# A change to a kernel

A Trainium2 kernel in raw Bass. Each change is traced through the code before it is run; then its result is given, and at the end why.

## The inputs

From the reference program:

~~~python
D_MODEL = 1024
BATCH = 1
SEQ = 128
DEPTH = 2
DEC_BATCH = 1
DEC_SEQ = 256
PAST_LEN = 128
GRID_W = 64
N_EVEN = (DEPTH + 1) // 2
N_ODD = DEPTH // 2
EPS = 1e-6
GN_EPS = 64e-5
ROPE_BASE = 10000.0
Q_BLOCK = 128
H_A = 4
DK_A = 64
DV_A = 128
ALPHA_RANK = 16
GATE_NORM = 16.0
CHUNK = 64
H_B = 8
N_B = 64
W_LORA = 64
A_LORA = 64
G_LORA = 128
H_C = 8
Q_RANK = 256
KV_RANK = 128
NOPE_C = 64
ROPE_C = 32
DV_C = 64
H_D = 4
DH_D = 64
DV_D = 128
N_EXPERTS = 16
N_GROUPS = 4
EXPERTS_PER_GROUP = N_EXPERTS // N_GROUPS
TOP_K = 2
D_FF_EXPERT = 512
MIX_WIDTH = H_A * DV_A + H_B * N_B
EVEN_SPLITS = (H_A * DK_A, H_A * DK_A, H_A * DV_A, H_A * DV_A, 2 * ALPHA_RANK,
               H_B * N_B, H_B * N_B, H_B * N_B, 2 * W_LORA, 2 * A_LORA, G_LORA)
ODD_SPLITS = (Q_RANK, KV_RANK, ROPE_C, H_D * 2 * DH_D, H_D * 2 * DH_D, H_D * DV_D)
EVEN_COLS = sum(EVEN_SPLITS)
ODD_COLS = sum(ODD_SPLITS)
kernel_name = 'hybrid_diffusion_prefix_trunk_step'
~~~

The reference program's inputs, by name, type and shape:

~~~text
x_prompt: float32 [1, 128, 1024]
x_sample: float32 [1, 256, 1024]
state_gla: float32 [1, 1, 2, 4, 64, 128]
state_rwkv: float32 [1, 1, 2, 8, 64, 64]
cache_mla_ckv: float32 [1, 1, 128, 128]
cache_mla_krope: float32 [1, 1, 128, 32]
cache_diff_k: float32 [1, 1, 4, 2, 128, 64]
cache_diff_v: float32 [1, 1, 4, 128, 128]
c: float32 [1, 1024]
c_ctx: float32 [1024]
norm_g: float32 [2, 2, 1024]
w_mod: float32 [2, 1024, 6144]
b_mod: float32 [2, 6144]
ev_w_in: float32 [1, 1024, 3488]
gla_a_up: float32 [1, 2, 16, 256]
gla_a_b: float32 [1, 2, 256]
gla_o_g: float32 [1, 128]
rw_w0: float32 [1, 2, 512]
rw_w2: float32 [1, 2, 64, 512]
rw_a0: float32 [1, 2, 512]
rw_a2: float32 [1, 2, 64, 512]
rw_g2: float32 [1, 128, 512]
rw_kk: float32 [1, 512]
rw_ka: float32 [1, 512]
rw_rk: float32 [1, 8, 64]
rw_gn_g: float32 [1, 512]
rw_gn_b: float32 [1, 512]
ev_w_out: float32 [1, 1024, 1024]
od_w_in: float32 [1, 1024, 1952]
mla_qa_g: float32 [1, 256]
mla_q_up: float32 [1, 256, 768]
mla_kva_g: float32 [1, 128]
mla_kv_up: float32 [1, 128, 1024]
mla_qn_g: float32 [1, 96]
mla_kn_g: float32 [1, 96]
diff_qn_g: float32 [1, 64]
diff_kn_g: float32 [1, 64]
diff_lam: float32 [1, 4, 64]
diff_subln_g: float32 [1, 128]
od_w_out: float32 [1, 1024, 1024]
moe_w_router: float32 [1024, 16]
moe_b_router: float32 [16]
moe_w_gate: float32 [2, 16, 1024, 512]
moe_w_up: float32 [2, 16, 1024, 512]
moe_w_down: float32 [2, 16, 512, 1024]
~~~

## The kernel

This version passes the check below. Parts that the changes do not touch are left out, as marked.

~~~python
import math
from contextlib import ExitStack
import concourse.bass as bass
from concourse import mybir
F32 = mybir.dt.float32
I32 = mybir.dt.int32
ALU = mybir.AluOpType
ACT = mybir.ActivationFunctionType
AX = mybir.AxisListType
P = 128
D = 1024
KD = D // P
# ... lines 13 to 17 left out
NE = 16
FF = 512
KF = FF // P
SLOTS = 3
CHUNK = KD * 512
EWL, EAA, EGL, EAL, EKB, ER, EQ, EK_, EVB, EV, EG, EVEN = 0, 128, 256, 384, 416, 928, 1440, 1696, 1952, 2464, 2976, 3488
# ... lines 24 to 41 left out
GRP = 32
SETS = 3
CAP = SETS * GRP
# ... lines 45 to 71 left out
def build(nc, io, known):
    seen = {}
    count = {"pe": 0, "act": 0, "dve": 0, "pool": 0}
    with ExitStack() as ctx:
        def sb(name, cols, rows=P):
            return ctx.enter_context(nc.sbuf_tensor(name, [rows, cols], F32))
        sems = {}
        def sem(name):
            if name not in sems:
                sems[name] = ctx.enter_context(nc.semaphore(name))
            return sems[name]
# ... lines 83 to 89 left out
        def when(*name):
            engine, value = known.get(name, ("pe", 1)) if known is not None else ("pe", 1)
            if known and name not in known:
                raise KeyError(name)
            return sem(engine), value
        def end(engine, stage):
            seen[("end", engine, stage)] = (engine, count[engine])
        def meet(eng, me, stage, others=("pe", "act", "dve")):
            for e in others:
                if e != me:
                    s, value = when("end", e, stage)
                    if value > 0:
                        eng.wait_ge(s, value)
        PB = ctx.enter_context(nc.psum_tensor("PB", [P, 8, 512], F32))
# ... lines 104 to 107 left out
        ring = sb("ring", SLOTS * CHUNK)
        gate = sb("gate", 2 * 2 * D)
        modT = sb("modT", 2 * 96)
# ... lines 111 to 122 left out
        def C(name, lo=0, n=None):
            s, w = _C[name]
            return cst[:, s + lo:s + (w if n is None else lo + n)]
# ... lines 126 to 130 left out
        mrow = gate[:, 0:D].rearrange("p (b n) -> p b n", b=2)
        scTv = scT[:, :].rearrange("p (k c) -> p k c", c=32)
        zeros = gate[:, D:2 * D]
        modTv = modT[:, :].rearrange("p (l j c) -> p l j c", l=2, c=2)
# ... lines 135 to 145 left out
        E = take(2 * EVEN).rearrange("p (t n) -> p t n", t=2)
# ... lines 147 to 175 left out
        spare = ring[:, 2 * CHUNK:3 * CHUNK]
# ... lines 177 to 211 left out
        slots_x = take(3 * CHUNK)
# ... lines 213 to 220 left out
        mask = small[:, 176:224]
# ... lines 222 to 229 stand in the diff
        def R(rows, name, lo=0, n=None):
# ... lines 231 to 252 stand in the diff
        EARLY = 2
# ... lines 254 to 256 left out
        def loop(S, base, stride, land, land_base, rows, stores):
            return dict(S=S, base=base, k=stride, land=land, land_base=land_base, rows=rows, stores=stores)
# ... lines 259 to 267 left out
        half = NE // 2
        per = [sum(1 for n in stream[:first] if where[n[2]] == m) for m in range(SLOTS)]
        per1 = [sum(1 for n in stream[first:] if where[n[2]] == m) for m in range(SLOTS)]
        for n in stream[first:]:
            landed[n[2]] += 16 * half
        w_land1 = [sem(f"w_landed{m + 3}") for m in range(3)]
        blk = steps("blk")
        x_land = [sem(f"x_landed{b}") for b in range(2)]
        y_st = [sem(f"y_stored{b}") for b in range(2)]
# ... lines 277 to 283 stand in the diff
                                   ([sem(f"ext{l}_x_landed")], 0), ([sem(f"ext{l}_y_stored")], 48)))
# ... lines 285 to 287 left out
        def _(sp):
            owner = [None] * SLOTS
            def load(kind, src, name):
                s = where[name]
# ... lines 292 to 297 stand in the diff
                for m in range(3):
                    sp.wait_ge(*steps_of(L, "gu" if m < 2 else "dn", i, c - L["k"]))
                    sp.dma_start(wslot[b][m], io["w_moe"][l][m][bass.ds(e, 1)].rearrange("e p n -> (e p) n"))\
# ... lines 301 to 316 stand in the diff
                        weights(L, l, i, b, b, i * 2 + b)
                sp.wait_ge(*when("rows", l))
                n_extra = nc.sync.value_load(xtab[0:1, 7:8], min_val=0, max_val=NX)
                with sp.If(n_extra > 0):
                    X = extra_loop[l]
                    sp.wait_ge(*steps_of(L, "gu", None, NE - 1))
                    sp.wait_ge(*steps_of(L, "dn", None, NE - 1))
                    with sp.Fori(0, NX) as i:
                        e = nc.sync.value_load(xtab[0:1, bass.ds(i, 1)], min_val=0, max_val=NE - 1)
                        weights(X, l, i, 0, 0, e)
                        sp.wait_ge(*steps_of(X, "xT_p", i, -1))
                        sp.dma_start(xb[0:CAP, 0, :], Xd[bass.ds(i * CAP + NE * CAP, CAP), :]).then_inc(X["rows"][0][0], 16)
                sp.wait_ge(*when("y_all", l))
            for t in range(TILES):
# ... lines 331 to 337 stand in the diff
            for item in stream[first:]:
                load(*item)
            experts(1)
            for t in range(TILES):
                sp.wait_ge(*when("x_moe", 1, t))
                sp.dma_start(io["y"][t], xv[:, t, :]).then_inc(sem("st_y"), 16)
            sp.wait_ge(sem("st_y"), TILES * 16)
        @block.gpsimd
        def _(pool):
# ... lines 347 to 359 left out
            def late_rows(g):
                meet(pool, "pool", f"units{g}")
# ... lines 362 to 367 left out
            def level_blocks(g, n, q, v, lvl):
# ... lines 369 to 378 left out
                if v == 1:
# ... lines 380 to 382 left out
                    nc.gpsimd.tensor_tensor(XT, bc(C("eye"), 1, 4), XT, ALU.subtract).then_inc(*tick("pool", "XT", *w, 0))
# ... lines 384 to 398 left out
            def prep(g, n, a, name, i):
                pool.wait_ge(*when(name, g, n))
                k = tok[n % 2]
                rows = kkn[:, i, :] if a == 0 else E[:, i, ER:ER + 512]
# ... lines 403 to 435 left out
            def experts(l):
# ... lines 437 to 439 left out
                pool.wait_ge(*when("rows", l))
# ... lines 441 to 448 left out
                with pool.Fori(0, half) as i:
# ... lines 450 to 460 left out
            meet(pool, "pool", "moe0")
# ... lines 462 to 471 left out
            dma(io["new_ckv"], O[:, 0, OCKV:OCKV + 128], "st_cache")
            dma(io["new_krope"], O[:, 0, OKR:OKR + 32], "st_cache")
            for m in range(8):
                dma(io["new_dk"][m // 2, m % 2], O[:, 0, OKD + 64 * m:OKD + 64 * m + 64], "st_cache")
            for h in range(4):
                dma(io["new_dv"][h], O[:, 0, OVD + 128 * h:OVD + 128 * h + 128], "st_cache")
            pool.wait_ge(sem("st_cache"), 14 * 16)
# ... lines 479 to 481 left out
        def _(pe):
            reader = [None] * 8
            def claim(b, *name):
                if reader[b] is not None:
                    pe.wait_ge(*when(*reader[b]))
                reader[b] = name
            def mm(out, lhsT, rhs, start=True, stop=True, **k):
                return nc.tensor.matmul(out, lhsT, rhs, start=start, stop=stop, **k)
            def tp(out, in_, n=P):
                return nc.tensor.transpose(out, in_, ident[0:n, 0:n])
            def chunk_landed(*name):
                pe.wait_ge(w_land[where[name]], landed[name])
                return slot[where[name]]
            def mod_rows(l, n, h, bank):
                w = slot[where[("modr", l, n)]]
                if h == 0:
                    chunk_landed("modr", l, n)
                    claim(bank, "mrow", l, n)
                for j in range(4):
# ... lines 501 to 511 stand in the diff
                    pe.wait_ge(*when("diag", l, s, n))
                    claim(4 + n % 2, "gate", l, s, n)
                    mm(PB[:, 4 + n % 2, :], C("ones"), tokm[:, n, :]).then_inc(*tick("pe", "spread", l, s, n))
# ... lines 515 to 523 left out
            def project(name, tiles, chunks, width, after=None):
                bank = 0
                for n in range(chunks):
                    w = chunk_landed(*name, n)
                    ncol = min(512, width - 512 * n)
                    for i, t in enumerate(tiles):
                        claim(bank % 4, *name, "evac", n, i)
                        for k in range(KD):
                            ins = mm(PB[:, bank % 4, 0:ncol], hTv[:, k, t * P:(t + 1) * P], w[:, k, 0:ncol],
                                     k == 0, k == KD - 1)
                        bank += 1
# ... lines 535 to 538 left out
            def lora_T(g, i):
                pe.wait_ge(*when("lora", g, i))
                claim(6 + i, "loT", g, i)
                for j, (c0, n) in enumerate([(EWL, 128), (EAA, 128), (EGL, 128), (EAL, 32)]):
# ... lines 543 to 550 left out
            def gla_sums(g, n):
                i, d = units[g][n]
                inc, rest = (C("le"), C("gt")) if d == 0 else (C("ge"), C("lt"))
# ... lines 554 to 611 left out
            def prep(g, n, part, banks):
# ... lines 613 to 616 left out
                if part == 0:
                    pe.wait_ge(*when("loT", g, i))
                    for m, (w, bank) in enumerate(((w2, banks[0]), (a2, banks[1]))):
# ... lines 620 to 622 left out
                        mm(PB[:, bank, :], loT[r, i, m, :], w[r, :], False, True).then_inc(*tick("pe", ("zw", "za")[m], *u))
# ... lines 624 to 640 left out
            def gram(g, n):
                for q in range(2):
                    for j in (2 * q, 2 * q + 1):
                        pe.wait_ge(*when("TT", g, n, j))
                    first, low = ((6, 0), (4, 2))[q]
                    for b in range(2):
                        claim(first + b, "G", g, n, q)
                    for jj in range(2):
                        T = TT[:, 2 * q + jj, :, :]
                        for a in range(2):
                            for b in range(2):
                                k = slice(64 * b, 64 * b + 64)
                                ins = both(lambda c, r: mm(PB[r, first + b, 256 * jj + 128 * a:256 * jj + 128 * a + 128],
# ... lines 654 to 663 left out
            def product(bank, at, q, left, right):
                for m in range(4):
                    ins = both(lambda c, r: mm(PB[r, bank, at + 64 * m:at + 64 * m + 64], left[r, 4 * q + m, :],
                                               right[r, 4 * q + m, :]))
                return ins
            def values(i, h):
                return E[:, i, EVB + 64 * h:EVB + 64 * h + 64]
            def masked(h, a, ar):
                at = 256 * (h // 2 % 2) + 128 * a + 64 * ar
                return G4[:, 2 * (h // 4) + h % 2, at:at + 64]
            def levels(g, n, last):
                i, d = units[g][n]
                def between(q):
                    if q == 0:
# ... lines 678 to 680 left out
                        for h in range(8):
                            ins = both(lambda c, r: mm(PB[r, 6, 64 * place(h):64 * place(h) + 64], masked(h, 1, 0)[r, :],
# ... lines 683 to 690 stand in the diff
                        gla_turn(g, n)
# ... lines 692 to 714 left out
            def solve(g, n):
# ... lines 716 to 730 left out
                for h in range(8):
                    both(lambda c, r: mm(PB[64 - 64 * c:128 - 64 * c, 2, 64 * h:64 * h + 64], k[r, 3, 64 * h:64 * h + 64],
                                         values(i, h)[r, :], h == 0, False, skip_group_check=True))
                    both(lambda c, r: mm(PB[r, 3, 64 * h:64 * h + 64], masked(h, 1, 1)[r, :], values(i, h)[r, :], h == 0, False,
# ... lines 735 to 777 left out
            def even_out(g, i, t):
# ... lines 779 to 792 stand in the diff
                for b in range(2):
# ... lines 794 to 797 left out
            def router(l):
# ... lines 799 to 818 left out
                for t in range(TILES + 1):
                    for q in range(t):
                        ins = mm(PB[:, 1, 16 * t:16 * t + 16], M("ones"), mask[:, 16 * q:16 * q + 16], q == 0,
                                 t == TILES and q == t - 1)
# ... lines 823 to 828 stand in the diff
                pe.wait_ge(*steps_of(L, "xT_a", i, c - 1))
# ... lines 830 to 833 left out
            def gate_up(L, i, c, b):
# ... lines 835 to 838 left out
                for m in range(2):
                    pe.wait_ge(*loads_of(L, L["land"][b][m], L["land_base"][b][m], i, c))
                    w = wslot[b][m].rearrange("p (k n) -> p k n", k=KD)
                    for k in range(KD):
                        rows = [xT[:, b, CAP * k + GRP * s:CAP * k + GRP * s + GRP] for s in range(SETS)]
                        for s in range(SETS):
                            mm(PB[GRP * s:GRP * s + GRP, 2 + 2 * m + b, 0:FS], rows[s], w[:, k, 0:FS], k == 0, k == KD - 1)
                        for s in range(SETS):
                            ins = mm(PB[CAP:P, 2 + 2 * m + b, 128 * s:128 * s + 128], rows[s], w[:, k, FS:FF],
# ... lines 848 to 858 left out
            def down(L, i, c, b):
# ... lines 860 to 863 left out
                w = wslot[b][2].rearrange("p (k n) -> p k n", k=KF)
                for h in range(2):
                    for k in range(KF):
                        rows = [hidT[:, b, CAP * k + GRP * s:CAP * k + GRP * s + GRP] for s in range(SETS)]
                        for s in range(SETS):
                            mm(PB[GRP * s:GRP * s + GRP, 6 + h, 0:FS], rows[s], w[:, k, FS * h:FS * h + FS], k == 0, k == KF - 1)
                        for s in range(SETS):
                            ins = mm(PB[CAP:P, 6 + h, 128 * s:128 * s + 128], rows[s],
# ... lines 872 to 874 left out
            def experts(l):
                for b in range(8):
                    if reader[b] is not None:
                        pe.wait_ge(*when(*reader[b]))
                    reader[b] = None
                L = base_loop[l]
# ... lines 881 to 885 left out
                with pe.Fori(0, half - 1) as i:
# ... lines 887 to 891 left out
                down(L, None, NE - 2, 0)
                hidden_T(L, None, NE - 1, 1, 0)
                down(L, None, NE - 1, 1)
                n_extra = nc.tensor.value_load(xtab[0:1, 7:8], min_val=0, max_val=NX)
                with pe.If(n_extra > 0):
                    X = extra_loop[l]
                    for step in ("hT_v", "y_a", "y_v"):
                        pe.wait_ge(*steps_of(L, step, None, NE - 1))
# ... lines 900 to 905 left out
            def odd_keys_queries():
# ... lines 907 to 918 left out
                for n in range(len(head_items)):
# ... lines 920 to 939 stand in the diff
                for b in range(2):
# ... lines 941 to 962 left out
            def attend():
# ... lines 964 to 988 left out
                def values(u):
                    vs = operands(u)[2]
                    pe.wait_ge(*when("probT", u))
                    claim(4 + u % 2, "ov", u)
                    w = 64 if units[u][1] < 8 else 128
                    for k, v in enumerate(vs):
                        ins = mm(PB[:, 4 + u % 2, 0:w], probT[:, u % 2, k, :], v, k == 0, k == len(vs) - 1)
                    ins.then_inc(*tick("pe", "pv", u))
# ... lines 997 to 1012 left out
            for n in range(EARLY_MODS):
# ... lines 1014 to 1017 left out
                if n:
                    mod_columns(0, n - 1, 2 + (n - 1) % 2, (n - 1) % 2)
                if n == 1:
                    norm(0, 0, (0,))
            mod_columns(0, EARLY_MODS - 1, 2 + (EARLY_MODS - 1) % 2, (EARLY_MODS - 1) % 2)
            for g, tiles in enumerate(((0,), (1, 2))):
# ... lines 1024 to 1042 left out
                for k in range(4):
                    claim(k, *reader[k])
# ... lines 1045 to 1066 left out
                for i, t in enumerate(tiles):
                    even_out(g, i, t)
# ... lines 1069 to 1074 stand in the diff
                            pe.wait_ge(*when("hT", 1, 0, t, b))
                    project(("oin",), (0, 1, 2), 4, ODD)
# ... lines 1077 to 1083 left out
                end("pe", f"mixer{l}")
# ... lines 1085 to 1089 left out
        def _(act):
# ... lines 1091 to 1095 left out
            def root(*name):
                act.wait_ge(*when("var", *name))
                n = known_n[name[0]]
                fn(small[:, 0:n], small[:, 0:n], ACT.Sqrt, "root", *name)
            def copies(name, tiles, chunks, width, dst, after=None):
                bank = 0
                for n in range(chunks):
                    ncol = min(512, width - 512 * n)
                    for i in range(len(tiles)):
                        if bank % 2 == 0:
                            act.wait_ge(*when(*name, "p", n, i))
                            fn(dst[:, i, 512 * n:512 * n + ncol], PB[:, bank % 4, 0:ncol], ACT.Copy, *name, "evac", n, i)
                        bank += 1
# ... lines 1109 to 1113 left out
            def squares(l, s):
# ... lines 1115 to 1117 left out
                root("norm", l, s)
            def modulated(l, s, tiles=range(TILES)):
                for t in tiles:
                    act.wait_ge(*when("xnT", l, s, t, 1))
                    cond = 0 if t == 0 else 1
                    for k in range(4, 8):
                        fn(hTv[:, k, t * P:(t + 1) * P], PB[:, 7, 128 * (k - 4):128 * (k - 4) + 128], ACT.Identity,
                           *(("hT", l, s, t, 1) if k == 7 else ()), scale=mulAv[:, l, s, k, cond:cond + 1],
                           bias=modTv[:, l, 24 * s + k, cond:cond + 1])
# ... lines 1127 to 1150 left out
            def mod_row(l, n, bank, b):
                act.wait_ge(*when("modr", l, n))
                fn(mrow[:, b, :], PB[:, bank, :], ACT.Copy, "mrow", l, n)
# ... lines 1154 to 1160 left out
            def gla_sums(g, n):
# ... lines 1162 to 1165 left out
                fn(tg[:, 0, :], PB[:, 7, 0:256], ACT.Exp, scale=s, bias=C("bias", 7, 1))
                fn(tg[:, 1, :], PB[:, 7, 0:256], ACT.Exp, scale=-s)
                fn(tg[:, 2, :], PB[:, 7, 256:512], ACT.Exp, "g_exp", g, n, scale=s)
            def totals(g, n):
# ... lines 1170 to 1175 left out
                fn(small[:, 32:40], PB[:, 6, 16:24], ACT.Exp, "e_wc", g, n, scale=-RW / 2, bias=C("bias", 6, 1))
# ... lines 1177 to 1181 left out
            def prep(g, n, part, banks):
# ... lines 1183 to 1192 left out
                elif part == 1:
# ... lines 1194 to 1196 left out
                    fn(k[:, 0, :], PB[:, banks[0], :], ACT.Exp, "e_exc", *u, scale=-RW / 2, bias=C("bias", 3 * d, 1))
                    act.wait_ge(*when("sum_inc", *u))
                    fn(k[:, 1, :], PB[:, banks[1], :], ACT.Exp, "e_inc", *u, scale=-RW / 2, bias=C("bias", 3 * d + 2, 1))
                else:
                    act.wait_ge(*when("rates", *u))
                    fn(tmpE[1], PB[:, banks[1], :], ACT.Exp, "e_dec", *u, scale=RW / 2, bias=C("bias", 3 * d + 1, 1))
# ... lines 1203 to 1208 left out
            def levels(g, n, last):
                for v in range(1, 6):
# ... lines 1211 to 1213 left out
                    if v == 1:
# ... lines 1215 to 1220 stand in the diff
                            prep(g, n + 1, 0, (2, 3))
# ... lines 1222 to 1227 left out
            def solve(g, n):
# ... lines 1229 to 1231 left out
                act.wait_ge(*when("maps", g, n))
# ... lines 1233 to 1242 stand in the diff
                act.wait_ge(*steps_of(L, "gu", i, c - L["k"]))
# ... lines 1244 to 1259 left out
            def experts(l):
                L = base_loop[l]
# ... lines 1262 to 1265 left out
                with act.Fori(0, half - 1) as i:
# ... lines 1267 to 1270 left out
                for n in (NE - 2, NE - 1):
                    store(L, None, n, n % 2, slice(n * CAP, (n + 1) * CAP))
                n_extra = nc.scalar.value_load(xtab[0:1, 7:8], min_val=0, max_val=NX)
                with act.If(n_extra > 0):
                    X = extra_loop[l]
                    for b in range(2):
                        act.wait_ge(*stores_of(L, y_st[b], L["stores"][1], None, NE - 2 + b))
                    with act.Fori(0, NX) as i:
                        rows_copy(X, i, 0, 0)
                        silu(X, i, 0, 0)
                        store(X, i, 0, 0, bass.ds(i * CAP + NE * CAP, CAP))
                    act.wait_ge(*stores_of(X, X["stores"][0][0], X["stores"][1], None, NX - 1))
                for b in range(2):
                    act.wait_ge(*stores_of(L, y_st[b], L["stores"][1], None, NE - 2 + b))
# ... lines 1285 to 1292 left out
            for n in range(EARLY_MODS):
                mod_row(0, n, n % 2, n % 2)
            act.wait_ge(*when("mulA", 0, 0))
            modulated(0, 0, (0,))
            for g, tiles in enumerate(((0,), (1, 2))):
                if g:
                    meet(act, "act", "out_g0")
                def ahead(n):
# ... lines 1301 to 1307 left out
                    if n == 2:
                        for i in range(len(tiles)):
                            root("kk", g, i)
# ... lines 1311 to 1318 left out
                if g == 0:
                    act.wait_ge(*when("zeros"))
                    act.dma_start(Xd.rearrange("(b p) d -> p b d", p=CAP), bc(zeros[0:CAP, :], 1, NE + NX))\
                        .then_inc(sem("xd_zero"), 16)
                for n in range(len(units[g])):
# ... lines 1324 to 1326 left out
                    if g == 0 and n == 0:
                        act.dma_start(Yd[NE * CAP:ROWS, :].rearrange("(b p) d -> p b d", p=CAP), bc(zeros[0:CAP, :], 1, NX))\
# ... lines 1329 to 1332 left out
                for i in range(len(tiles)):
                    even_out(g, i)
# ... lines 1335 to 1340 stand in the diff
                    for t in range(TILES):
# ... lines 1342 to 1345 left out
                    fn(small[:, 0:6], small[:, 0:6], ACT.Sqrt, "root", "c")
# ... lines 1347 to 1349 left out
                    fn(small[:, 80:128], small[:, 80:128], ACT.Sqrt, "root", "d")
# ... lines 1351 to 1354 left out
                    for n in range(len(head_items)):
                        act.wait_ge(*when("var", "h", n))
                        v = small[:, 16 + 8 * (n % 2):24 + 8 * (n % 2)]
# ... lines 1358 to 1365 stand in the diff
                        n = 128 if u < 16 else 384
# ... lines 1367 to 1378 left out
                        if m == 15:
                            root("dd", u // 16)
                end("act", f"mixer{l}")
# ... lines 1382 to 1384 left out
                for t in range(TILES):
                    for b in range(2):
                        act.wait_ge(*when("htok_p", l, t, b))
# ... lines 1388 to 1393 stand in the diff
        @block.vector
        def _(dve):
# ... lines 1396 to 1399 left out
            def tt(out, a, b, op, *name):
                step(V.tensor_tensor(out, a, b, op), *name)
# ... lines 1402 to 1410 left out
            def rstd(n, scale, eps, *name):
                ts(small[:, 0:n], small[:, 0:n], scale, eps, ALU.mult, ALU.add, "var", *name)
# ... lines 1413 to 1427 stand in the diff
                        dve.wait_ge(*when("spread", l, 0, n))
                    col = modTv[:, l, 24 * s + 16 + 4 * (n % 2):24 * s + 20 + 4 * (n % 2), n // 2]
# ... lines 1430 to 1450 left out
            def modulated(l, s, tiles=range(TILES)):
                for t in tiles:
                    cond = 0 if t == 0 else 1
                    dve.wait_ge(*when("xnT", l, s, t, 0))
                    for k in range(4):
                        ts(hTv[:, k, t * P:(t + 1) * P], PB[:, 6, 128 * k:128 * k + 128],
                           mulAv[:, l, s, k, cond:cond + 1], modTv[:, l, 24 * s + k, cond:cond + 1],
                           ALU.mult, ALU.add, *(("hT", l, s, t, 0) if k == 3 else ()))
            def copies(name, tiles, chunks, width, dst, after=None):
                bank = 0
                for n in range(chunks):
                    ncol = min(512, width - 512 * n)
                    for i in range(len(tiles)):
                        if bank % 2:
                            dve.wait_ge(*when(*name, "p", n, i))
                            cp(dst[:, i, 512 * n:512 * n + ncol], PB[:, bank % 4, 0:ncol], *name, "evac", n, i)
                        bank += 1
# ... lines 1468 to 1488 left out
            def gla_rates(g, i):
                dve.wait_ge(*when("ln", g, i))
# ... lines 1491 to 1536 left out
            def gram(g, n):
                d = units[g][n][1]
                tri, lvl_t = (C("tri0"), C("lvl1")) if d == 0 else (C("tri1"), C("lvl0"))
                for q in range(2):
                    first, low = ((6, 0), (4, 2))[q]
                    dve.wait_ge(*when("gram", g, n, q))
                    for b in range(2):
                        tt(G4[:, 2 * q + b, :].rearrange("p (x n) -> p x n", x=4),
                           PB[:, first + b, :].rearrange("p (x n) -> p x n", x=4), bc(tri, 1, 4), ALU.mult,
# ... lines 1546 to 1551 left out
                    tt(X, bc(C("eye"), 1, 4), X, ALU.subtract, "X", g, n, q, 0)
            def levels(g, n, last):
                for v in range(1, 6):
                    if v == 4:
                        gla_att(g, n)
                    for q in range(2):
# ... lines 1558 to 1560 left out
                            tt(X8[:, m4, :], X8[:, m4, :], PB[:, q, 256:512].rearrange("p (h n) -> p h n", h=4),
                               ALU.subtract, "X", g, n, q, v)
# ... lines 1563 to 1568 stand in the diff
                if not last:
                    prep(g, n + 1, 3)
            def solve(g, n):
# ... lines 1572 to 1575 left out
                tt(MT, bc(C("eye"), 1, 8), PB[:, 1, :].rearrange("p (h n) -> p h n", h=8), ALU.add, "MT", g, n)
            def chain(g, n, step, first):
# ... lines 1578 to 1584 left out
                if step:
                    dve.wait_ge(*when("yy", g, n, 1))
                    if first:
# ... lines 1588 to 1590 left out
            def even_out(g, i):
# ... lines 1592 to 1595 left out
                r = rstd(4, 1.0 / 128, EPS, "og", g, i)
# ... lines 1597 to 1608 left out
                tt(y, y, R(rowsG, "rw_gn_b"), ALU.add)
                tt(h8(tmp), h8(E[:, i, EVB:EVB + 512]), bc(bon[:, i, :], 2, 64), ALU.mult)
# ... lines 1611 to 1618 stand in the diff
                    cp(hTv[:, 4 * b:4 * b + 4, t * P:(t + 1) * P], PB[:, 6 + b, :].rearrange("p (k n) -> p k n", k=4),
                       "mT", l, t, b)
            def residual(l):
                bank = 0
                diagonals(l, 0)
                gate_rows(l, 0)
                for n in range(2):
                    for t in range(TILES):
# ... lines 1627 to 1629 left out
                        tt(tmp, PB[:, bank % 4, :], gv, ALU.mult, "outp", l, "evac", n, t)
                        xs = xv[:, t, 512 * n:512 * n + 512]
                        tt(xs, xs, tmp, ALU.add)
                        bank += 1
# ... lines 1634 to 1636 left out
            def route(l):
                at = [0]
                def w(n):
                    at[0] += n
                    return route_w[:, at[0] - n:at[0]]
# ... lines 1642 to 1649 left out
                tie = bc(C("tie").rearrange("p (e j) -> p e j", e=4), 1, 12)
# ... lines 1651 to 1711 left out
                V.tensor_copy(xT[:, b, 4 * CAP:8 * CAP], PB[:, 1, 0:4 * CAP]).then_inc(L["S"]["xT_v"], 1)
# ... lines 1713 to 1715 left out
                V.tensor_tensor(hid[:, b, :], sil[:, b, :], PB[:, 4 + b, 0:FS], ALU.mult).then_inc(L["S"]["hid"], 1)
# ... lines 1717 to 1719 left out
                V.tensor_copy(hidT[:, b, :], PB[:, 0, 0:KF * CAP]).then_inc(L["S"]["hT_v"], 1)
# ... lines 1721 to 1723 left out
                V.tensor_copy(yb[:, b, FS:YS], PB[:, 7, 0:FS]).then_inc(L["S"]["y_v"], 1)
            def experts(l):
# ... lines 1726 to 1741 left out
                with dve.If(n_extra > 0):
                    X = extra_loop[l]
                    for b in range(2):
                        dve.wait_ge(*stores_of(L, y_st[b], L["stores"][1], None, NE - 2 + b))
# ... lines 1746 to 1778 left out
            def heads_norm(n):
# ... lines 1780 to 1782 left out
                dve.wait_ge(*when("root", "h", n))
# ... lines 1784 to 1810 left out
            def odd_prepare():
# ... lines 1812 to 1819 left out
                dve.wait_ge(*when("root", "c"))
# ... lines 1821 to 1836 left out
                dve.wait_ge(*when("root", "d"))
# ... lines 1838 to 1840 left out
                for n in range(len(head_items)):
# ... lines 1842 to 1848 left out
                        pair_out("dkT", 1)
# ... lines 1850 to 1859 stand in the diff
                end("dve", "odd_prep")
# ... lines 1861 to 1904 left out
            for n in range(EARLY_MODS):
                mod_chunk(0, n, 2 + n % 2)
            modulated(0, 0, (0,))
            scale_rows(0, 0, 2)
            ahead = [(S[name], EARLY) for S in [blk] + [X["S"] for X in extra_loop] for name in S]
# ... lines 1910 to 1912 left out
            for g, tiles in enumerate(((0,), (1, 2))):
# ... lines 1914 to 1947 left out
                first = [i not in [k for k, d in units[g][:n]] for n, (i, d) in enumerate(units[g])]
                for n in range(len(units[g])):
                    turns(g, n)
                    if n:
                        chain(g, n - 1, 1, first[n - 1])
# ... lines 1953 to 1955 left out
                    chain(g, n, 0, first[n])
                    gla_state(g, n, 1)
                    gla_out(g, n, first[n])
                chain(g, n, 1, first[n])
# ... lines 1960 to 1964 left out
                for i, t in enumerate(tiles):
                    even_out(g, i)
                    mixed(0, t)
# ... lines 1968 to 1973 stand in the diff
                    odd_prepare()
                    attend()
                residual(l)
                end("dve", f"mixer{l}")
                norm(l, 1)
# ... lines 1979 to 1984 stand in the diff
def constants():
# ... lines 1986 to 1997 left out
    put("half", np.arange(P)[:, None] // CH == np.arange(2)[None, :])
# ... lines 1999 to 2012 left out
    put("fold", np.arange(P)[:, None] % 32 == np.arange(2)[None, :])
    m = np.zeros((P, NMOE), np.float32)
    for name, v in (("earlier", a < b), ("ones", 1.0), ("row0", np.arange(NE) * CAP), ("extra", np.arange(112) // 16),
# ... lines 2016 to 2018 left out
    for kind, dim in (("c", 32), ("d", 64)):
        half = dim // 2
        inv = (1.0 / (np.float32(10000.0) ** (np.arange(0, half, 2, dtype=np.float32) / np.float32(half)))).astype(np.float32)
# ... lines 2022 to 2093 left out
~~~

## The check

Each version is built for the chip and then run in the instruction-level simulator with its race detector on. The run must end, and the outputs must be finite and agree with the reference within bounds. A version can fail by a data race, a semaphore race, a deadlock, NaN or inf, wrong values, a read of memory that it has not written, or a refusal by the build. The simulator fills memory that was never written with NaN and refuses most reads of bytes that still belong to an earlier tile.

## Change 1, to the kernel above

~~~diff
--- before.py
+++ after.py
@@ -222,8 +222,8 @@
         yg = slots_x[:, 0:6 * D].rearrange("p (c d) -> p c d", c=6)
         assert 2 * KD * CAP + 4 * FS == TILES * D
         htok = arena[:, 3 * CHUNK + 2 * D:3 * CHUNK + 2 * D + TILES * D].rearrange("p (t d) -> p t d", t=TILES)
-        wslot = [[ring[:, m * CHUNK:(m + 1) * CHUNK] for m in range(3)],
-                 [slots_x[:, m * CHUNK:(m + 1) * CHUNK] for m in range(3)]]
+        wslot = [[slots_x[:, m * CHUNK:(m + 1) * CHUNK] for m in range(3)],
+                 [ring[:, m * CHUNK:(m + 1) * CHUNK] for m in range(3)]]
         def M(name):
             a, w = _M[name]
             return cmoe[:, a:a + w]
@@ -231,22 +231,28 @@
             s, w = _R[name]
             return rows[:, s + lo:s + (w if n is None else lo + n)]
         EARLY_MODS = 4
-        mods_at = {(0, 0): [(0, n) for n in range(4, 8)], (1, 0): [(0, n) for n in range(8, 12)],
-                   (1, 1): [(1, n) for n in range(4)]}
-        mods_odd = [(1, n) for n in range(4, 12)]
+        mods_unit = {(0, 0): (0, 4), (0, 1): (0, 5), (1, 0): (0, 6), (1, 1): (0, 7), (1, 2): (0, 8), (1, 3): (0, 9)}
+        mods_out = {(1, 0): (0, 10), (1, 1): (0, 11)}
+        mods_route = [(1, n) for n in range(4)]
+        mods_join = [(1, 4), (1, 5), (1, 6)]
+        mods_odd = [(1, n) for n in range(7, 12)]
         stream = [("mod", (0, n), ("modr", 0, n)) for n in range(EARLY_MODS)]
         for g in range(2):
             stream += [("mix", MIX_EIN + n, ("ein", g, n)) for n in range(7)]
-            stream += [("mod", ln, ("modr", *ln)) for at, lns in mods_at.items() if at[0] == g for ln in lns]
+            stream += [("mod", ln, ("modr", *ln)) for at, ln in mods_unit.items() if at[0] == g]
+        stream += [("mod", ln, ("modr", *ln)) for ln in mods_out.values()]
         stream += [("mix", MIX_EOUT + n, ("outp", 0, n)) for n in range(2)]
+        stream += [("mod", ln, ("modr", *ln)) for ln in mods_route]
         first, three = len(stream), EARLY_MODS + 7
+        stream += [("mod", ln, ("modr", *ln)) for ln in mods_join]
         stream += [("mix", MIX_OIN + n, ("oin", n)) for n in range(4)]
         stream += [("mod", ln, ("modr", *ln)) for ln in mods_odd]
         stream += [("mix", MIX_OOUT + n, ("outp", 1, n)) for n in range(2)]
+        again = first - len(mods_route)
         where, landed = {}, {}
         cnt = [0] * SLOTS
         for i, (kind, src, name) in enumerate(stream):
-            s = i % 3 if i < three else (i - three) % 2 if i < first else (i - first) % 3
+            s = i % 3 if i < three else (i - three) % 2 if i < again else (i - again + 2) % 3 if i < first else (i - first) % 3
             cnt[s] += 1
             where[name], landed[name] = s, 16 * cnt[s]
         w_land = [sem(f"w_landed{s}") for s in range(SLOTS)]
@@ -277,7 +283,7 @@
         base_loop, extra_loop = [], []
         for l in range(2):
             ring_base = [16 * (per[m] + l * (half + per1[m])) for m in range(SLOTS)]
-            base_loop.append(loop(blk, l * NE, 2, [w_land, w_land1], [ring_base, [16 * half * l] * 3],
+            base_loop.append(loop(blk, l * NE, 2, [w_land1, w_land], [[16 * half * l] * 3, ring_base],
                                   (x_land, 16 * half * l), (y_st, 48 * half * l + 48)))
             ext = [sem(f"ext{l}_w_landed{m}") for m in range(3)]
             extra_loop.append(loop(steps(f"ext{l}"), 0, 1, [ext], [[0] * 3],
@@ -292,6 +298,8 @@
                 if owner[s] is not None:
                     sp.wait_ge(*when(*owner[s]))
                 owner[s] = name
+                if name == ("modr", *mods_route[0]):
+                    meet(sp, "sp", "units1", ("pe", "act", "dve", "pool"))
                 dram = io["w_mod"][src[0], src[1]] if kind == "mod" else io["w_mix"][src]
                 sp.dma_start(ring[:, s * CHUNK:(s + 1) * CHUNK], dram).then_inc(w_land[s], 16)
             def weights(L, l, i, c, b, e):
@@ -301,16 +309,17 @@
                         .then_inc(L["land"][b][m], 16)
             def experts(l):
                 L = base_loop[l]
+                meet(sp, "sp", "out_g1" if l == 0 else "mixer1")
+                if l:
+                    sp.wait_ge(sem("st_cache"), 14 * 16)
+                weights(L, l, None, 0, 0, 0)
+                if l == 0:
+                    for item in stream[again:first]:
+                        load(*item)
                 for m in range(SLOTS):
                     if owner[m] is not None:
                         sp.wait_ge(*when(*owner[m]))
                     owner[m] = None
-                if l == 0:
-                    meet(sp, "sp", "units1", ("pe", "act", "dve", "pool"))
-                weights(L, l, None, 0, 0, 0)
-                meet(sp, "sp", f"mixer{l}")
-                if l:
-                    sp.wait_ge(sem("st_cache"), 14 * 16)
                 weights(L, l, None, 1, 1, 1)
                 with sp.Fori(1, half) as i:
                     for b in range(2):
@@ -331,7 +340,7 @@
                 sp.dma_start(xv[:, t, :], io["x"][t]).then_inc(sem("ld_x"), 16)
             load(*stream[0])
             sp.dma_start(cst[:, :], io["consts"]).then_inc(sem("ld_const"), 16)
-            for item in stream[1:first]:
+            for item in stream[1:again]:
                 load(*item)
             experts(0)
             sp.wait_ge(sem(f"combined{TILES - 1}"), 32)
@@ -501,11 +510,13 @@
                     ins = mm(PB[32 * j:32 * j + 32, bank, :], scTv[:, 4 * h + j, :], w[:, 4 * h + j, :], h == 0, h == 1)
                 if h == 1:
                     ins.then_inc(*tick("pe", "modr", l, n))
-            def mod_columns(l, n, bank, b):
+            def mod_columns(l, n, bank, b, at=0):
                 pe.wait_ge(*when("mrow", l, n))
-                claim(bank, "modT", l, n)
+                if at == 0:
+                    claim(bank, "modT", l, n)
+                reader[bank] = ("modT", l, n)
                 for j in range(4):
-                    ins = mm(PB[:, bank, 2 * j:2 * j + 2], mrow[:, b, 128 * j:128 * j + 128], C("fold"))
+                    ins = mm(PB[:, bank, at + 2 * j:at + 2 * j + 2], mrow[:, b, 128 * j:128 * j + 128], C("fold"))
                 ins.then_inc(*tick("pe", "modp", l, n))
             def spread_gates(l, s):
                 for n in range(4):
@@ -683,8 +694,12 @@
                                                        values(i, h)[r, :]))
                         ins.then_inc(*tick("pe", "rh", g, n))
                         gla_sums(g, n)
+                        for h in range(2):
+                            mod_rows(*mods_unit[g, n], h, 2)
                     if q == 1:
                         totals(g, n)
+                    if q == 2:
+                        mod_columns(*mods_unit[g, n], 3, 0)
                         if not last:
                             prep(g, n + 1, 0, (2, 3))
                     if q == 3:
@@ -779,14 +794,10 @@
                 pe.wait_ge(sem("ld_late"), 32 * (g + 1))
                 claim(5, "omix", g, i)
                 mm(PB[:, 5, :], loT[:, i, 2, :], g2w).then_inc(*tick("pe", "gm", g, i))
-                mods = mods_at[g, i]
-                for m, ln in enumerate(mods):
+                if (g, i) in mods_out:
                     for h in range(2):
-                        mod_rows(*ln, h, m % 2)
-                    if m:
-                        mod_columns(*mods[m - 1], 2 + (m - 1) % 2, (m - 1) % 2)
-                m = len(mods) - 1
-                mod_columns(*mods[m], 2 + m % 2, m % 2)
+                        mod_rows(*mods_out[g, i], h, 0)
+                    mod_columns(*mods_out[g, i], 2, 0)
                 mixed_T(("omix", g, i), lambda k: (oG if k < 4 else yR)[:, i, 128 * (k % 4):128 * (k % 4) + 128], t, 0)
             def mixed_T(name, src, t, l):
                 pe.wait_ge(*when(*name))
@@ -823,6 +834,16 @@
                     if t < TILES:
                         mm(PB[:, 1, 16 * t:16 * t + 16], M("earlier"), mask[:, 16 * t:16 * t + 16], t == 0, True)
                 ins.then_inc(*tick("pe", "places", l))
+                if l == 0:
+                    mod_series(mods_route, 6, 0)
+            def mod_series(mods, rows, bank):
+                for m, ln in enumerate(mods):
+                    for h in range(2):
+                        mod_rows(*ln, h, rows + m % 2)
+                    if m:
+                        mod_columns(*mods[m - 1], bank, (m - 1) % 2, 8 * (m - 1))
+                m = len(mods) - 1
+                mod_columns(*mods[m], bank, m % 2, 8 * m)
             def rows_T(L, i, c, b):
                 pe.wait_ge(*loads_of(L, L["rows"][0][b], L["rows"][1], i, c))
                 pe.wait_ge(*steps_of(L, "xT_v", i, c - 1))
@@ -920,20 +941,17 @@
                     heads_T(n)
                     if n + 2 < len(head_items):
                         heads_up(n + 2)
-                    if n:
+                    if 0 < n <= len(mods_odd):
                         mod_columns(*mods_odd[n - 1], 1, (n - 1) % 2)
-                    for h in range(2):
-                        mod_rows(*mods_odd[n], h, 0)
+                    if n < len(mods_odd):
+                        for h in range(2):
+                            mod_rows(*mods_odd[n], h, 0)
                     if n < TILES:
                         pe.wait_ge(*when("dqk", n))
                         pairs_T("dqT", n, lambda h: O[:, n, OQD + 128 * h:OQD + 128 * h + 128])
                         pairs_T("dkT", [0, 2, 3][n], lambda h: O[:, n, OKD + 128 * h:OKD + 128 * h + 128])
                     elif n == TILES:
                         pairs_T("dkT", 1, lambda h: cdk[:, 2 * h:2 * h + 2, :].rearrange("p m n -> p (m n)"))
-                mod_columns(*mods_odd[6], 1, 0)
-                for h in range(2):
-                    mod_rows(*mods_odd[7], h, 0)
-                mod_columns(*mods_odd[7], 1, 1)
             def heads_up(n):
                 kind, j = head_items[n]
                 pe.wait_ge(*when("cqT", j if kind == "q" else [0, 3, 1, 2][j]))
@@ -1069,6 +1087,7 @@
                 end("pe", f"out_g{g}")
             for l in range(2):
                 if l == 1:
+                    mod_series(mods_join, 0, 2)
                     norm(1, 0)
                     for t in range(TILES):
                         for b in range(2):
@@ -1215,6 +1234,7 @@
                         act.wait_ge(*when("rh", g, n))
                         fn(RH.rearrange("p h n -> p (h n)"), PB[:, 6, :], ACT.Copy, "RH", g, n, scale=-1.0)
                         gla_sums(g, n)
+                        mod_row(*mods_unit[g, n], 2, 0)
                     if v == 2:
                         totals(g, n)
                         if not last:
@@ -1233,10 +1253,9 @@
                 fn(QT.rearrange("p h n -> p (h n)"), PB[:, 0, :], ACT.Copy, "QT", g, n)
             known_n = {"norm": TILES, "kk": 8, "og": 4, "oy": 8, "dd": 4}
             def even_out(g, i):
-                for m, ln in enumerate(mods_at[g, i]):
-                    mod_row(*ln, m % 2, m % 2)
-                    if m == 1:
-                        root("og", g, i)
+                if (g, i) in mods_out:
+                    mod_row(*mods_out[g, i], 0, 0)
+                root("og", g, i)
                 root("oy", g, i)
             def rows_copy(L, i, c, b):
                 act.wait_ge(*steps_of(L, "xT_p", i, c))
@@ -1335,6 +1354,8 @@
                 end("act", f"out_g{g}")
             for l in range(2):
                 if l == 1:
+                    for m, ln in enumerate(mods_join):
+                        mod_row(*ln, m % 2, m % 2)
                     norm(1, 0)
                     copies(("oin",), (0, 1, 2), 4, ODD, O)
                     act.wait_ge(*when("oin", "evac", 3, 2))
@@ -1358,8 +1379,8 @@
                         fn(v, v, ACT.Sqrt, "root", "h", n)
                         if n + 2 < len(head_items):
                             heads_raw(n + 2)
-                        mod_row(*mods_odd[n], 0, n % 2)
-                    mod_row(*mods_odd[7], 0, 1)
+                        if n < len(mods_odd):
+                            mod_row(*mods_odd[n], 0, n % 2)
                     end("act", "odd_prep")
                     for u in range(48):
                         m = u % 16
@@ -1388,6 +1409,9 @@
                         fn(htok[:, t, 512 * b:512 * b + 512], PB[:, 2 + (2 * t + b) % 4, :], ACT.Copy,
                            "htok_c", l, t, b)
                     seen[("htok", l, t)] = ("act", count["act"])
+                if l == 0:
+                    for m, ln in enumerate(mods_route):
+                        mod_row(*ln, 6 + m % 2, m % 2)
                 act.wait_ge(*when("rows", l))
                 experts(l)
                 end("act", f"moe{l}")
@@ -1413,15 +1437,19 @@
                 dve.wait_ge(*when("root", *name))
                 step(V.reciprocal(small[:, 0:n], small[:, 0:n]))
                 return small[:, 0:n]
-            def mod_chunk(l, n, bank):
+            def mod_chunk(l, n, bank, at=0):
                 dve.wait_ge(*when("modp", l, n))
-                tt(modTv[:, l, 4 * n:4 * n + 4, :], PB[:, bank, 0:8].rearrange("p (j c) -> p j c", c=2),
+                tt(modTv[:, l, 4 * n:4 * n + 4, :], PB[:, bank, at:at + 8].rearrange("p (j c) -> p j c", c=2),
                    bc(cols[:, COL_BM + 48 * l + 4 * n:COL_BM + 48 * l + 4 * n + 4], 2, 2), ALU.add, "modT", l, n)
                 for s in range(2):
                     if n == 6 * s + 3:
                         ng = bc(cols[:, COL_NG + 8 * (2 * l + s):COL_NG + 8 * (2 * l + s) + 8], 2, 2)
                         stt(mulAv[:, l, s, :, :], modTv[:, l, 24 * s + 8:24 * s + 16, :], 1.0, ng, ALU.add, ALU.mult,
                             "mulA", l, s)
+            def mod_chunks(mods, bank):
+                dve.wait_ge(*when("modp", *mods[-1]))
+                for m, ln in enumerate(mods):
+                    mod_chunk(*ln, bank, 8 * m)
             def diagonals(l, s):
                 for n in range(4):
                     if s:
@@ -1563,6 +1591,8 @@
                         dve.wait_ge(*when("dxt", g, n, q, v))
                         tt(XT8[:, m4, :], XT8[:, m4, :], PB[:, 4 + q, 0:256].rearrange("p (h n) -> p h n", h=4),
                            ALU.subtract, "XT", g, n, q, v)
+                    if v == 1:
+                        mod_chunk(*mods_unit[g, n], 3)
                     if v > 2 and not last:
                         prep(g, n + 1, v - 3)
                 gla_state(g, n, 0)
@@ -1611,8 +1641,8 @@
                 tt(y, y, tmp, ALU.add)
                 dve.wait_ge(*when("gm", g, i))
                 tt(y, y, PB[:, 5, :], ALU.mult, "omix", g, i)
-                for m, ln in enumerate(mods_at[g, i]):
-                    mod_chunk(*ln, 2 + m % 2)
+                if (g, i) in mods_out:
+                    mod_chunk(*mods_out[g, i], 2)
             def mixed(l, t):
                 for b in range(2):
                     dve.wait_ge(*when("mixT", l, t, b))
@@ -1850,10 +1880,8 @@
                     heads_out(n)
                     if n + 2 < len(head_items):
                         heads_sum(n + 2)
-                    if n:
+                    if 0 < n <= len(mods_odd):
                         mod_chunk(*mods_odd[n - 1], 1)
-                for m in (6, 7):
-                    mod_chunk(*mods_odd[m], 1)
                 dve.wait_ge(*when("lamexp"))
                 tt(small[:, 62:63], small[:, 61:62], small[:, 60:61], ALU.subtract)
                 ts(small[:, 62:63], small[:, 62:63], -LAM_INIT, None, ALU.add, None)
@@ -1968,6 +1996,7 @@
                 end("dve", f"out_g{g}")
             for l in range(2):
                 if l == 1:
+                    mod_chunks(mods_join, 2)
                     norm(1, 0)
                     copies(("oin",), (0, 1, 2), 4, ODD, O)
                     dve.wait_ge(*when("oin", "evac", 3, 1))
@@ -1979,6 +2008,8 @@
                 if l == 1:
                     dve.wait_ge(*when("caches_stored"))
                 route(l)
+                if l == 0:
+                    mod_chunks(mods_route, 0)
                 experts(l)
                 end("dve", f"moe{l}")
     return seen
~~~

### Trace

1. The hunks, in the diff's order.
- `wslot` swaps: parity 0 becomes `slots_x`, parity 1 becomes `ring`.
- The `mods_*` lists, `stream`, `again` and slot formula change: ring slots and `w_landed*` counts.
- `base_loop` swaps its `w_land`/`w_land1` pairs.
- SP: a `units1` meet moves into `load`; expert 0's weights load after `out_g1`; route loads come next; the first loop stops at `again`.
- PE: `mod_columns` gets `at`; modulation rows enter `between` (bank 2), columns go to bank 3, and next-unit `prep` moves from `q == 1` to `q == 2`; `even_out` keeps only `mods_out`; `mod_series` is added (rows 6/7, columns 0; rows 0/1, columns 2); `odd_keys_queries` is shortened.
- ACT: matching `mod_row` calls; `root("og")` becomes unconditional.
- DVE: `mod_chunk` gets `at`, `mod_chunks` is new, and calls move.

2. Stream counts. Four early, 7 + 2 for group 0, 7 + 4 for group 1, 2 out and 2 `outp` give 28; four route items give `first` = 32. So `again` = 28 and `three` = 11. Item 11, `(0,4)`, takes slot 0, last held by item 9; item 12 takes slot 1, held by item 10; item 13 takes slot 0 after `(0,4)`. Items 26 and 27, the `outp` chunks, take slots 1 and 0. Route items 28 to 31 take slots 2, 0, 1, 2, and join items 32 to 34 take 0, 1, 2. Every chunk appears once: layer 0 has 0–3, 4–9, 10, 11; layer 1 has 0–3, 4–6, 7–11. PE consumption follows this order.

3. Is slot 2, which is also `spare`, overwritten early? Between items 11 and 27 only slots 0 and 1 are used. Item 28 has name `("modr", 1, 0)`, so `meet(sp, "sp", "units1", ("pe", "act", "dve", "pool"))` runs before its DMA. The old weights load had the same guard. Closed by that added line.

4. Landing counts. `per` counts `stream[:first]`, including route loads; layer-0 expert loads in ring start at `16 * per[m]`. Later stream items add `16 * half`, and `per1` covers join and odd items. Parity 0 uses `w_land1`, base `16 * half * l`. Both halves of the swap agree with `wslot`. Ring weights for expert 1 come after the owner waits, so route modulation reads are finished. After `experts(0)`, owners are `None`, but SP has waited on `y_all` and `combined`, following expert 15's use of ring. No count can be met by the wrong load.

5. Can route loads hang SP? Item 31 waits on `modr` of `(1,0)`, issued by PE at the end of `router(0)`. That point needs norm and DVE masks, neither dependent on expert weights. Expert 0's weights have an earlier landing place, and their step wait is covered by `EARLY` = 2. SP, PE, ACT and DVE each run the route series before `experts(0)`; no cycle there.

6. The arena: `weights(L, l, None, 0, 0, 0)` now fills `slots_x` after `out_g1` instead of `mixer0`. Does `residual(0)` or `norm(0, 1)` still read those bytes? `xv`, `hTv`, `tmp` and `tokm` are among the operands seen. Definitions of most of them are omitted, so their placement cannot be checked. `E` is consumed by `even_out`, before each engine's `end`. The overlay for `htok` starts at `3 * CHUNK + 2 * D`. No printed line places a live residual operand in `slots_x`. For layer 1, `mixer1` and `st_cache` precede the load, covering `O`. This remains a risk, not a demonstrated race.

7. The mrow staging: `mrow = gate[:, 0:D]`, which also carries gate data. Route rows are written after `residual(0)`: ACT waits for PE's `modr`, PE's router follows DVE's masks, and DVE's route follows its residual. Four 512-column spreads per `s` fill 2D of a 4D `gate`; whether the `s = 1` half avoids `mrow` rests on unprinted lines. Within a series the order is rows 0, rows 1, columns 0, rows 2, columns 1. ACT overwrites `mrow[0]` only after `modr` 2, behind columns 0. The Trainium skill states that matmuls complete in program order, so this closes.

8. PSUM banks in the series. Rows 6/7 are claimed at `h == 0`, waiting on the last reader. Columns 0, 8, 16, 24 of bank 0 get one claim at `at == 0`; `mod_chunks` waits for the last `modp` before any read, so PE writing and DVE reading never meet in that bank. Join columns 0, 8, 16 in bank 2 follow the same form. The skill notes that first-flag matmuls clear bits and not data, so packed single matmuls keep earlier columns. `reader` ends as the last `modT`, which PE waits on.

9. Does the interleave in `levels` cycle? PE issues rows in `between(0)`; ACT copies at `v == 1`; PE issues columns at `between(2)`, then `prep` part 0. DVE waits for them at the end of its `v == 1` pass. The question is whether `between(2)` needs DVE's `v == 2` result. Calls of `between` are omitted. If there is one call per `q` and two per level, `between(2)` lies in level 2, needing only level-1 results already issued by DVE before its wait; bank 3's claim in `prep` then resolves. If it were one call per level, DVE would block PE. ACT's part 0 remains after totals at `v == 2`, compatible with the former layout. The printed lines do not show a cycle.

10. Remaining consumers. `even_out` for `(1,0)` and `(1,1)` uses bank 0 rows and bank 2 columns with claims; ACT's order, `mod_row`, `og`, `oy`, fits PE's `gm`, rows, columns, then `mixed_T`. Chunks 4 and 5 precede `diagonals(0, 0)`, chunk 9 makes `mulA` before `norm(0, 1)`, and route chunks 0–3 make `mulA(1, 0)` before `norm(1, 0)`. In the odd loop the former tail used item 7 after seven heads; five modulations with columns at `n` = 1 to 5 fit, alternating `mrow`. Chunk 9 of layer 1 falls there, before `norm(1, 1)`.

11. Weighing: counts, slots, claims and staging close. The riskiest access is the early write into `slots_x`, guarded only by `out_g1` and the later-used arena layout; next is DVE's wait inside level 1, a possible deadlock if the omitted call positions differ. Neither is established by a printed line, so the forecast is a pass with reservations.

Verdict before the run: it passes the check (chance of passing: 62 in 100).

### Result

The version passed the check.

## Why change 1 passed

A near version failed with a data race:

~~~text
PsumBankConflict: PSUM bank conflict (core 0): DVE READ(PB) and the earlier PE WRITE(PB) both use PSUM bank 0, partitions 0-31, and nothing orders them: the earlier instruction is PE instruction #3990 and engine DVE is only synchronized with PE instructions through #3978.
Prior Instruction I-5844 :  PE Matmult out=[dt.float32@PB_set+14:[[4096, 128], [1, 2]]] in=[dt.float32@cst_set+2267:[[2269, 128], [1, 2]], dt.float32@gate_set+896:[[4096, 128], [1, 128]]] start_tensor_calc=True stop_tensor_calc=True tile_size=(128, 128) tile_position=(0, 0)  update:S[pe]++1
[cut]
~~~

From that version to this one:

~~~diff
--- before.py
+++ after.py
@@ -1447,4 +1447,8 @@
                         stt(mulAv[:, l, s, :, :], modTv[:, l, 24 * s + 8:24 * s + 16, :], 1.0, ng, ALU.add, ALU.mult,
                             "mulA", l, s)
+            def mod_chunks(mods, bank):
+                dve.wait_ge(*when("modp", *mods[-1]))
+                for m, ln in enumerate(mods):
+                    mod_chunk(*ln, bank, 8 * m)
             def diagonals(l, s):
                 for n in range(4):
@@ -1993,6 +1997,5 @@
             for l in range(2):
                 if l == 1:
-                    for m, ln in enumerate(mods_join):
-                        mod_chunk(*ln, 2, 8 * m)
+                    mod_chunks(mods_join, 2)
                     norm(1, 0)
                     copies(("oin",), (0, 1, 2), 4, ODD, O)
@@ -2007,6 +2010,5 @@
                 route(l)
                 if l == 0:
-                    for m, ln in enumerate(mods_route):
-                        mod_chunk(*ln, 0, 8 * m)
+                    mod_chunks(mods_route, 0)
                 experts(l)
                 end("dve", f"moe{l}")
~~~

The likeliest break was packing several modulation chunks into one PSUM bank. `mod_series(mods_route, 6, 0)` writes columns 0, 8, 16 and 24 of bank 0, but `mod_columns` claims only `if at == 0`. For later chunks it sets `reader[bank]` without waiting, so PE does not wait for DVE. The line that keeps this right is in `mod_chunks`: `dve.wait_ge(*when("modp", *mods[-1]))`. It precedes every read, when PE's writes of the series to that bank are done.

The near version called `mod_chunk` directly, waiting only for each chunk's own `modp`. In the message, `PB_set+14` is `at` 8 plus 2*3, and `gate_set+896` is `mrow` half 1 at 384: the last matmul for route chunk `(1, 1)`. DVE was synchronized through #3978. The gap to #3990 is 12, fitting eight row and four column matmuls after chunk `(1, 0)`'s `modp`, so DVE's read is likely that chunk's. Columns differ, but the bank is shared. The PSUM page of the Trainium skill gives the rule: order engines by bank and quadrant, not address. The join series in bank 2 had the same pattern; its conflict is not run. In the old kernel, `even_out` alternated banks 2 and 3 with a claim for every chunk.

On a chip. No chip run of this version is shown, and a pass in the simulator leaves that open.

The trace in hindsight. The forecast was right. Step 8 decided it: one claim at `at == 0`, and `mod_chunks` waiting for the last `modp` before any read, which is what the near version lacked. One clause of step 5 is false: SP does not run the route loads before `experts(0)` but inside it, after expert 0's weights; the conclusion that there is no cycle stands, since the run ended. The recount holds: `again` 28, `first` 32, the slots, and layer 1's split into 0–3, 4–6 and 7–11. Step 6 (early fill of `slots_x`), step 7 (the `gate` halves) and step 9 (calls of `between`) rested on left-out lines; step 9 guessed two calls per level. The pass settles those doubts for the simulator only. Step 11 ranked the `slots_x` write as riskiest, whereas the near run shows the packed bank was the place that broke.

To carry over. When a change packs several results into one PSUM bank and claims the bank only for the first, check that the reader waits for the last write to that bank, since disjoint columns do not separate two engines.
